# Mixer weight hi/lo split done in quarters during the previous step's matmuls, with the adaLN steps rescheduled and the rope tables loaded earlier

A Trainium2 kernel in raw Bass, reviewed for correctness before it was run.

## The reference

~~~python
import jax, jax.numpy as jnp
from jax import lax
import numpy as np
D_MODEL = 1024
BATCH = 1
SEQ = 512
DEPTH = 2
GRID_W = 64
CTX_LEN = 256
HEAD_DIM = 128
N_Q_HEADS = 4
N_KV_HEADS = 2
ATTN_WIDTH = N_Q_HEADS * HEAD_DIM
KV_WIDTH = N_KV_HEADS * HEAD_DIM
CONV_WIDTH = D_MODEL - ATTN_WIDTH
SHORT_CONV_K = 3
IN_PROJ_WIDTH = ATTN_WIDTH + 2 * KV_WIDTH + 3 * CONV_WIDTH
PROJ_SPLITS = (ATTN_WIDTH,
               ATTN_WIDTH + KV_WIDTH,
               ATTN_WIDTH + 2 * KV_WIDTH,
               ATTN_WIDTH + 2 * KV_WIDTH + CONV_WIDTH,
               ATTN_WIDTH + 2 * KV_WIDTH + 2 * CONV_WIDTH)
Q_BLOCK = 128
ROPE_THETA = 10000.0
POOL_WINDOWS = (2, 4, 8, 16)
N_POOL_GROUPS = len(POOL_WINDOWS)
POOL_GROUP = D_MODEL // N_POOL_GROUPS
D_FF = 2816
FFN_CONV_K = 3
N_MOD = 6
EPS = 1e-6
N_EVEN = (DEPTH + 1) // 2
N_ODD = DEPTH // 2
kernel_name = "hybrid_gqa_shortconv_pool_convglu_dit"
def rms_norm(x, gain):
    xf = x.astype(jnp.float32)
    y = xf * lax.rsqrt(jnp.mean(xf * xf, axis=-1, keepdims=True) + EPS)
    return (y * gain.astype(jnp.float32)).astype(x.dtype)
def modulate(h, shift, scale):
    return h * (1.0 + scale) + shift
def dwconv_centred(h, w):
    k = w.shape[0]
    p = k // 2
    n = h.shape[1]
    hp = jnp.pad(h, ((0, 0), (p, p), (0, 0)))
    return sum(hp[:, j:j + n] * w[j] for j in range(k))
def axial_rope_tables(rows):
    row_ids = jnp.repeat(jnp.arange(rows), GRID_W).astype(jnp.float32)
    col_ids = jnp.tile(jnp.arange(GRID_W), rows).astype(jnp.float32)
    axis_dim = HEAD_DIM // 2
    inv_freq = jnp.power(ROPE_THETA, -jnp.arange(0, axis_dim, 2, dtype=jnp.float32) / axis_dim)
    ang = jnp.stack([row_ids[:, None] * inv_freq, col_ids[:, None] * inv_freq], axis=1)
    return jnp.cos(ang), jnp.sin(ang)
def apply_axial_rope(x, cos, sin):
    b, n, h, d = x.shape
    xr = x.reshape(b, n, h, 2, 2, d // 4)
    x1, x2 = xr[..., 0, :], xr[..., 1, :]
    c = cos[None, :, None].astype(x.dtype)
    s = sin[None, :, None].astype(x.dtype)
    out = jnp.stack([x1 * c - x2 * s, x2 * c + x1 * s], axis=-2)
    return out.reshape(b, n, h, d)
def gqa_softmax(qg, k, v):
    scores = jnp.einsum('bqkgd,btkd->bkgqt', qg, k).astype(jnp.float32) * (HEAD_DIM ** -0.5)
    p = jax.nn.softmax(scores, axis=-1).astype(v.dtype)
    return jnp.einsum('bkgqt,btkd->bqkgd', p, v)
def latent_attention(q, k_lat, v_lat, k_ctx, v_ctx):
    b, n, hq, hd = q.shape
    g = hq // N_KV_HEADS
    k_all = jnp.concatenate([k_ctx, k_lat], axis=1)
    v_all = jnp.concatenate([v_ctx, v_lat], axis=1)
    nblk = n // Q_BLOCK
    qb = q.reshape(b, nblk, Q_BLOCK, N_KV_HEADS, g, hd).transpose(1, 0, 2, 3, 4, 5)
    out = lax.map(lambda qblk: gqa_softmax(qblk, k_all, v_all), qb)
    return out.transpose(1, 0, 2, 3, 4, 5).reshape(b, n, hq * hd)
def context_attention(q, k, v):
    b, n, hq, hd = q.shape
    qg = q.reshape(b, n, N_KV_HEADS, hq // N_KV_HEADS, hd)
    return gqa_softmax(qg, k, v).reshape(b, n, hq * hd)
def split_projection(p, q_gain, k_gain):
    b, n, _ = p.shape
    q, k, v, gate_b, gate_c, x_in = jnp.split(p, PROJ_SPLITS, axis=-1)
    q = rms_norm(q.reshape(b, n, N_Q_HEADS, HEAD_DIM), q_gain)
    k = rms_norm(k.reshape(b, n, N_KV_HEADS, HEAD_DIM), k_gain)
    v = v.reshape(b, n, N_KV_HEADS, HEAD_DIM)
    return q, k, v, gate_b, gate_c, x_in
def even_mixer(a_lat, a_ctx, cos, sin, w_in, q_gain, k_gain, conv_w, w_out, with_ctx_out):
    b, lc, _ = a_ctx.shape
    if with_ctx_out:
        cq, ck, cv, cgb, cgc, cxin = split_projection(a_ctx @ w_in, q_gain, k_gain)
    else:
        ckv = a_ctx @ w_in[:, ATTN_WIDTH:ATTN_WIDTH + 2 * KV_WIDTH]
        ck, cv = jnp.split(ckv, 2, axis=-1)
        ck = rms_norm(ck.reshape(b, lc, N_KV_HEADS, HEAD_DIM), k_gain)
        cv = cv.reshape(b, lc, N_KV_HEADS, HEAD_DIM)
    q, k, v, gate_b, gate_c, x_in = split_projection(a_lat @ w_in, q_gain, k_gain)
    q = apply_axial_rope(q, cos, sin)
    k = apply_axial_rope(k, cos, sin)
    attn = latent_attention(q, k, v, ck, cv)
    conv = gate_b * dwconv_centred(gate_c * x_in, conv_w)
    y_lat = jnp.concatenate([attn, conv], axis=-1) @ w_out
    y_ctx = None
    if with_ctx_out:
        c_attn = context_attention(cq, ck, cv)
        c_conv = cgb * dwconv_centred(cgc * cxin, conv_w)
        y_ctx = jnp.concatenate([c_attn, c_conv], axis=-1) @ w_out
    return y_lat, y_ctx
def pool_mixer(h, pool_w, pool_scale):
    b, n, d = h.shape
    hf = h.astype(jnp.float32)
    cs = jnp.pad(jnp.cumsum(hf, axis=1), ((0, 0), (1, 0), (0, 0)))
    t = jnp.arange(n)
    groups = []
    for gi, w in enumerate(POOL_WINDOWS):
        lo = jnp.clip(t - w // 2, 0, n)
        hi = jnp.clip(t + w - w // 2, 0, n)
        sl = slice(gi * POOL_GROUP, (gi + 1) * POOL_GROUP)
        csg = cs[:, :, sl]
        mean = (csg[:, hi] - csg[:, lo]) / (hi - lo).astype(jnp.float32)[None, :, None]
        groups.append(mean - hf[:, :, sl])
    pooled = jnp.stack(groups, axis=2).astype(h.dtype)
    mixed = jnp.einsum('bngc,gce->bnge', pooled, pool_w).reshape(b, n, d)
    return mixed * pool_scale
def conv_glu(h, w_up, conv_w, conv_b, w_down):
    gate, val = jnp.split(h @ w_up, 2, axis=-1)
    gate = dwconv_centred(gate, conv_w) + conv_b
    return (jax.nn.silu(gate) * val) @ w_down
def setup_inputs(seed: int = 0) -> dict:
    key = jax.random.key(seed)
    ks = jax.random.split(key, 24)
    f32 = jnp.float32
    nrm = lambda k, shape, s: jax.random.normal(k, shape, f32) * s
    d = D_MODEL
    return {
        "x": nrm(ks[0], (BATCH, SEQ, d), 1.0),
        "c": nrm(ks[1], (BATCH, d), 1.0),
        "ctx": nrm(ks[2], (BATCH, CTX_LEN, d), 1.0),
        "c_ctx": nrm(ks[3], (d,), 1.0),
        "ada_w": nrm(ks[4], (DEPTH, d, N_MOD * d), 0.5 * d ** -0.5),
        "ada_b": nrm(ks[5], (DEPTH, N_MOD * d), 0.02),
        "mix_norm": 1.0 + nrm(ks[6], (DEPTH, d), 0.02),
        "ffn_norm": 1.0 + nrm(ks[7], (DEPTH, d), 0.02),
        "even_w_in": nrm(ks[8], (N_EVEN, d, IN_PROJ_WIDTH), d ** -0.5),
        "even_q_gain": 1.0 + nrm(ks[9], (N_EVEN, HEAD_DIM), 0.02),
        "even_k_gain": 1.0 + nrm(ks[10], (N_EVEN, HEAD_DIM), 0.02),
        "even_conv_w": nrm(ks[11], (N_EVEN, SHORT_CONV_K, CONV_WIDTH), SHORT_CONV_K ** -0.5),
        "even_w_out": nrm(ks[12], (N_EVEN, ATTN_WIDTH + CONV_WIDTH, d), (ATTN_WIDTH + CONV_WIDTH) ** -0.5),
        "odd_pool_w": nrm(ks[13], (N_ODD, N_POOL_GROUPS, POOL_GROUP, POOL_GROUP), POOL_GROUP ** -0.5),
        "odd_pool_scale": 1.0 + nrm(ks[14], (N_ODD, d), 0.02),
        "ffn_w_up": nrm(ks[15], (DEPTH, d, 2 * D_FF), d ** -0.5),
        "ffn_conv_w": nrm(ks[16], (DEPTH, FFN_CONV_K, D_FF), FFN_CONV_K ** -0.5),
        "ffn_conv_b": nrm(ks[17], (DEPTH, D_FF), 0.02),
        "ffn_w_down": nrm(ks[18], (DEPTH, D_FF, d), D_FF ** -0.5),
    }
def reference(x, c, ctx, c_ctx, ada_w, ada_b, mix_norm, ffn_norm, even_w_in, even_q_gain, even_k_gain,
              even_conv_w, even_w_out, odd_pool_w, odd_pool_scale, ffn_w_up, ffn_conv_w, ffn_conv_b, ffn_w_down):
    b, n, d = x.shape
    rows = n // GRID_W
    cos, sin = axial_rope_tables(rows)
    silu_c = jax.nn.silu(c)
    silu_cc = jax.nn.silu(c_ctx)
    h_ctx = ctx
    for l in range(DEPTH):
        ctx_later = any(j % 2 == 0 for j in range(l + 1, DEPTH))
        need_ctx = (l % 2 == 0) or ctx_later
        mod_lat = (silu_c @ ada_w[l] + ada_b[l])[:, None, :]
        sh1, sc1, g1, sh2, sc2, g2 = jnp.split(mod_lat, N_MOD, axis=-1)
        a_lat = modulate(rms_norm(x, mix_norm[l]), sh1, sc1)
        if need_ctx:
            mod_ctx = (silu_cc @ ada_w[l] + ada_b[l])[None, None, :]
            csh1, csc1, cg1, csh2, csc2, cg2 = jnp.split(mod_ctx, N_MOD, axis=-1)
            a_ctx = modulate(rms_norm(h_ctx, mix_norm[l]), csh1, csc1)
        if l % 2 == 0:
            e = l // 2
            y_lat, y_ctx = even_mixer(a_lat, a_ctx, cos, sin, even_w_in[e], even_q_gain[e], even_k_gain[e],
                                      even_conv_w[e], even_w_out[e], ctx_later)
        else:
            o = l // 2
            y_lat = pool_mixer(a_lat, odd_pool_w[o], odd_pool_scale[o])
            y_ctx = pool_mixer(a_ctx, odd_pool_w[o], odd_pool_scale[o]) if ctx_later else None
        x = x + g1 * y_lat
        f_lat = modulate(rms_norm(x, ffn_norm[l]), sh2, sc2)
        x = x + g2 * conv_glu(f_lat, ffn_w_up[l], ffn_conv_w[l], ffn_conv_b[l], ffn_w_down[l])
        if ctx_later:
            h_ctx = h_ctx + cg1 * y_ctx
            f_ctx = modulate(rms_norm(h_ctx, ffn_norm[l]), csh2, csc2)
            h_ctx = h_ctx + cg2 * conv_glu(f_ctx, ffn_w_up[l], ffn_conv_w[l], ffn_conv_b[l], ffn_w_down[l])
    return x
_drawn_inputs = setup_inputs
def setup_inputs(seed=0):
    import zlib
    import numpy as np
    out = dict(_drawn_inputs(seed))
    spreads = {}
    factors = {'ctx': 7.528,
     'c_ctx': 2.768,
     'mix_norm': 5.342,
     'ffn_norm': 34.449,
     'even_q_gain': 64.0,
     'even_k_gain': 64.0,
     'odd_pool_scale': 64.0,
     'ffn_conv_b': 50.305}
    for name, (base, spread) in spreads.items():
        noise = np.random.default_rng([zlib.crc32(name.encode()), seed]).standard_normal(out[name].shape)
        drawn = base * np.exp(spread * noise) if base else spread * noise
        out[name] = __import__('jax').numpy.asarray(drawn.astype(out[name].dtype))
    for name, factor in factors.items():
        out[name] = (out[name] * factor).astype(out[name].dtype)
    return out
~~~

## The kernel before

This version passed the check below.

Parts that the change does not touch are left out, as marked.

~~~python
import numpy as np
import concourse.bass as bass
from concourse import mybir
from contextlib import ExitStack
from typing import NamedTuple
P = 128
D, SEQ, CTX = 1024, 512, 256
KT = D // P
TT = SEQ // P
HQ, HKV, HD = 4, 2, 128
KEYS = CTX + SEQ
JT = KEYS // P
FF = 2816
FT = FF // P
PARTS = [(0, 8), (8, 8), (16, 6)]
WINDOWS = (2, 4, 8, 16)
PAD = 8
EPS = 1e-6
GRID_W = 64
THETA = 10000.0
W_IN_COLS = [0, 512, 768, 256, 1536, 2048, 1024, 1792, 2304, 1280]
OUT0 = 10
FFN_SLOTS = FT + 4 * len(PARTS)
FFN_N = [OUT0 + 4, OUT0 + 4 + FFN_SLOTS + 1]
POOL_N = OUT0 + 4 + FFN_SLOTS
N_SLOTS = FFN_N[1] + FFN_SLOTS
ADA_SLOTS = 8
ADA_RING = 3
W_BEFORE = [2, 3]
C_C, C_CC, C_ADAB, C_MIXN, C_FFNN, C_POOL, C_QG, C_KG, C_ECW = 0, 8, 16, 112, 128, 144, 152, 153, 154
C_ROWS = [128, 38, 88, 88]
# ... lines 32 to 34 left out
def c_fcb(layer):
    return 256 + 128 * layer + 3 * FT
def last_gen(n):
    if n == 0:
        return 6
    if n == 1:
        return 8
    return n + 8 if n < POOL_N else n + 11
def mixer_schedule():
    s = []
    attention = {}
    for h in range(HQ):
        t0 = 15 * h
        for q in range(4):
            attention.setdefault(t0 + 2 * q, []).append(("sc", h, q))
            attention.setdefault(t0 + 2 * q + 2, []).insert(0, ("pn", h, q))
        for j in range(JT):
            attention.setdefault(t0 + 9 + j, []).extend([("tr", h, j)] + ([("pv", h, j - 1)] if j else []))
        attention.setdefault(t0 + 15, []).extend([("pv", h, JT - 1), ("o", h)])
    head_tiles = {
        1: {2: [("st", 0)], 3: [("st", 1)], 5: [("rot", 0)], 6: [("rot", 1), ("qf", 0)], 7: [("qf", 1)]},
        2: {0: [("st", 2), ("st", 3)], 1: [("st", 4), ("qf", 2)], 3: [("rot", 3)], 4: [("rot", 4), ("qf", 3)],
            5: [("qf", 4)]},
        4: {0: [("st", 5)], 1: [("st", 6)], 5: [("rot", 5)], 6: [("rot", 6), ("qf", 5)], 7: [("qf", 6)]}}
    ada_slots = {3: 0, 4: 1, 6: 2, 7: 3, 9: 4, 10: 5, 12: 6, 13: 7}
    conv = {5: ("cvc", 0), 6: ("cvb", 0), 8: ("cvc", 1), 9: ("cvb", 1)}
    for n in range(OUT0 + 4):
        for k in range(8):
            s.extend(attention.get(8 * (n - 3) + k, []))
            s.append(("mm", n, k))
            s.extend(head_tiles.get(n, {}).get(k, []))
            if k == 4 and n in ada_slots:
                s.append(("ada", ada_slots[n]))
        s.append(("ev", n))
        if n < OUT0 + 3:
            s.append(("sp", n + 2))
        if n in conv:
            s.append(conv[n])
    return s
MIX = mixer_schedule()
T_USE = {u: i for i, u in enumerate(u for u in MIX if u[0] in ("ada", "tr") or u[0] in ("st", "rot") and u[1] >= 5)}
T_FFN0 = len(T_USE)
T_OUT = T_FFN0 + 12
T_READY = {u: i for i, u in enumerate(u for u in T_USE if u[0] != "ada")}
AUX_USE = {u: i + 2 for i, u in enumerate(u for u in MIX if u[0] in ("st", "rot") and u[1] < 5)}
AUX_NORM = [1, 2 + len(AUX_USE), 3 + len(AUX_USE), 4 + len(AUX_USE)]
SC_USE = {u: i for i, u in enumerate(u for u in MIX if u[0] == "sc")}
ROTS = [u for u in MIX if u[0] == "rot"]
ADA0 = 8
ADA1 = 12
BY_POOL = (6, 7)
POOL_ORDER = BY_POOL + tuple(range(6))
class Slot(NamedTuple):
    n: object
# ... lines 89 to 93 left out
START = [("tokens", 0), ("tokens", 1), ("ada", 0), ("tokens", 2), ("ada", 1), ("tokens", 3), ("ada", 2),
         ("tokens", 4), ("tokens", 5), ("ada", 3), ("ada", 4), ("ada", 5), ("ada", 6), ("ada", 7)]
def slot_at(n0, i=0, u=0):
    g0 = last_gen(n0)
    return Slot(n0 + u + 2 * i, (n0 + u) % 2, (n0 + u) // 2 + i, g0 + u + 2 * i, (g0 + u) % 2, (g0 + u) // 2 + i)
def build(nc, x, c, ctx, c_ctx, ada_w, ada_b, mix_norm, ffn_norm, w_in, q_gain, k_gain, conv_w, w_out,
          pool_w, pool_scale, w_up, fconv_w, fconv_b, w_down, ident_d, perm_d, rope_d, edge_counts_d, out):
    f32, f32r = mybir.dt.float32, mybir.dt.float32r
    ALU, ACT, AX = mybir.AluOpType, mybir.ActivationFunctionType, mybir.AxisListType
    with ExitStack() as stack:
        def sb(name, shape, dt=f32):
            return stack.enter_context(nc.sbuf_tensor(name, shape, dt))
        def sem(name):
            return stack.enter_context(nc.semaphore(name))
# ... lines 108 to 110 left out
        QK = HQ * SEQ + HKV * KEYS
# ... lines 112 to 136 left out
        ctx_t = [cb[:, :, :].rearrange("p a (b t) -> p (a b) t", b=2),
                 tbl[:, 2:4, :].rearrange("p a (b t) -> p (a b) t", b=2)]
        stage = tmp[:, :, :].rearrange("p (a b) t -> p a (b t)", b=2)
        p_t = tmp[:, :, :].rearrange("p a t -> p (a t)").rearrange("p (q k) -> p q k", q=4)
        ss, rstd, sq, nt = tmp[:, 0, :], tmp[:, 1, :], tmp[:, 2:4, :], tmp[:, 4:6, :]
        ada_flat = ada_raw[:, :, :].rearrange("p a b -> p (a b)")
        WP = SEQ + 2 * PAD
        tbl_flat = tbl[:, :, :].rearrange("p a t -> p (a t)")
        apads = [ada_flat[:, 0:WP], ada_flat[:, WP:2 * WP], tbl_flat[:, 0:WP], tbl_flat[:, WP:2 * WP]]
        dve_win = [ada_flat[:, 2 * WP:3 * WP], cb[:, :, :].rearrange("p a t -> p (a t)")[:, 0:WP]]
        pool_win = [tbl_flat[:, 2 * WP:3 * WP], acc[:, :, :].rearrange("p a t -> p (a t)")[:, 0:WP]]
        edge_counts = tbl_flat[:, 3 * WP:3 * WP + 16 * len(WINDOWS)].rearrange("p (g a t) -> p g a t", a=2, t=8)
        edge = small[:, :].rearrange("p (a t) -> p a t", t=8)
        pair = [stack.enter_context(nc.psum_tensor(f"pair{i}", [P, 2, SEQ], f32)) for i in range(2)]
        pS = stack.enter_context(nc.psum_tensor("pS", [P, 2, SEQ], f32))
        pT = stack.enter_context(nc.psum_tensor("pT", [P, SEQ], f32))
        pO = stack.enter_context(nc.psum_tensor("pO", [P, SEQ], f32))
        aux = [pS[:, 0, :], pS[:, 1, :], pO[:, :]]
        s_flat = pS[:, :, :].rearrange("p a t -> p (a t)")[:, 0:KEYS]
        const_loaded, rows_loaded, rope_loaded = sem("const_loaded"), sem("rows_loaded"), sem("rope_loaded")
        x_loaded = [sem(f"x_loaded{i}") for i in range(3)]
        w_loaded = [sem(f"w_loaded{i}") for i in range(2)]
        ada_loaded = [sem(f"ada_loaded{i}") for i in range(2)]
        count_loaded = sem("count_loaded")
        rows_zero, set_up = sem("rows_zero"), sem("set_up")
        mm_done = sem("mm_done")
        evac = [sem(f"evac{i}") for i in range(2)]
        ada_mm = sem("ada_mm")
        w_hi_done, w_split = sem("w_hi_done"), sem("w_split")
        t_ready, t_read = sem("t_ready"), sem("t_read")
        aux_ready = sem("aux_ready")
        aux_read = [sem(f"aux_read{i}") for i in range(3)]
        prod_done = sem("prod_done")
        acc_done = sem("acc_done")
        ada_ready = sem("ada_ready")
        ada3_loaded, row_copied, ada_cols = sem("ada3_loaded"), sem("row_copied"), sem("ada_cols")
        silu_done, mods_done, gains_done = sem("silu_done"), sem("mods_done"), sem("gains_done")
        ctx_ss, ctx_std, ctx_scaled = sem("ctx_ss"), sem("ctx_std"), sem("ctx_scaled")
        ctxa_full, ctxa_half, ctxa_ready = sem("ctxa_full"), sem("ctxa_half"), sem("ctxa_ready")
        sq_ready, ss_added = sem("sq_ready"), sem("ss_added")
        n_ready, a_half, a_ready = sem("n_ready"), sem("a_half"), sem("a_ready")
        pad_ready, pool_full = sem("pad_ready"), sem("pool_full")
        win_seq, win_summed = sem("win_seq"), sem("win_summed")
        qsq_ready, qn_ready, q_full, q_half, q_done = (
            sem("qsq_ready"), sem("qn_ready"), sem("q_full"), sem("q_half"), sem("q_done"))
        v_half = sem("v_half")
        s_ready, s_max, s_read, p_ready = sem("s_ready"), sem("s_max"), sem("s_read"), sem("p_ready")
        pt_half, pv_done, o_half, o_read = sem("pt_half"), sem("pv_done"), sem("o_half"), sem("o_read")
# ... lines 185 to 190 left out
        def aux_wait(eng, u):
            if u >= 3:
                eng.wait_ge(aux_read[u % 3], u // 3)
        ada_slot = [w_raw[:, 1, :], ada_flat, w_raw[:, 0, :]]
        ada_slot_loaded = [w_loaded[1], ada3_loaded, w_loaded[0]]
        ada_row_bank = [pT, pO]
# ... lines 197 to 246 left out
        FINAL_N = N_SLOTS - 4
        block = stack.enter_context(nc.Block())
        @block.sync
        def _(sp):
            sp.dma_start(ident[:], ident_d).then_inc(const_loaded, 16)
            sp.wait_ge(rows_zero, 1)
            stage_rows = acc[:, 0, :].rearrange("p (a b) -> p a b", a=4)
            def rows(t, r, src):
                n = src.shape[0]
                sp.dma_start(stage_rows[r:r + n, t, :], src).then_inc(rows_loaded, 16)
                return r + n
            r = rows(0, 0, c.rearrange("a (k p) -> (a k) p", p=P))
            r = rows(0, r, c_ctx.rearrange("(k p) -> k p", p=P))
            r = rows(0, r, ada_b.rearrange("l (k p) -> (l k) p", p=P))
            rows(0, r, mix_norm.rearrange("l (k p) -> (l k) p", p=P))
            r = rows(1, 0, ffn_norm.rearrange("l (k p) -> (l k) p", p=P))
            r = rows(1, r, pool_scale.rearrange("l (k p) -> (l k) p", p=P))
            r = rows(1, r, q_gain)
            r = rows(1, r, k_gain)
            rows(1, r, conv_w.rearrange("e t (k p) -> (e t k) p", p=P))
            for l in range(2):
                r = rows(2 + l, 0, fconv_w[l].rearrange("t (k p) -> (t k) p", p=P))
                rows(2 + l, r, fconv_b[l:l + 1].rearrange("a (k p) -> (a k) p", p=P))
            ada_v = ada_w[0].rearrange("(k p) n -> p k n", p=P)
            def load(r, src):
                nk = src.shape[1]
                for k in (0, nk // 2):
                    sp.dma_start(w_raw[:, r, k * 256:(k + nk // 2) * 256].rearrange("p (k n) -> p k n", n=256),
                                 src[:, k:k + nk // 2, :]).then_inc(w_loaded[r], 16)
            for kind, i in START:
                if kind == "tokens":
                    if i >= 3:
                        sp.wait_ge(mm_done, i - 2)
                    src = x[0, i * P:(i + 1) * P, :] if i < TT else ctx[0, (i - TT) * P:(i - TT + 1) * P, :]
                    sp.dma_start(stage[:, i % 3, :], src).then_inc(x_loaded[i % 3], 16)
                else:
                    if i >= ADA_RING:
                        sp.wait_ge(ada_mm, i - ADA_RING + 1)
                    for k in (0, 2):
                        sp.dma_start(ada_slot[i % ADA_RING][:, k * 512:(k + 2) * 512]
                                     .rearrange("p (k n) -> p k n", n=512),
                                     ada_v[:, i % 2 * 4 + k:i % 2 * 4 + k + 2, i // 2 * 512:(i // 2 + 1) * 512])\
                            .then_inc(ada_slot_loaded[i % ADA_RING], 16)
            sp.wait_ge(set_up, 1)
            sp.dma_start(perm, perm_d).then_inc(rope_loaded, 16)
            sp.dma_start(tbl[:, 0:2, :], rope_d.rearrange("p (a t) -> p a t", a=2)).then_inc(rope_loaded, 16)
            in_v = w_in[0].rearrange("(k p) n -> p k n", p=P)
            out_v = w_out[0].rearrange("(k p) n -> p k n", p=P)
            for n in range(OUT0 + 4):
                if n < 2:
                    sp.wait_ge(ada_mm, 6 + n)
                else:
                    sp.wait_ge(w_split, n - 1)
                src = in_v[:, :, W_IN_COLS[n]:W_IN_COLS[n] + 256] if n < OUT0 else \
                    out_v[:, :, (n - OUT0) * 256:(n - OUT0 + 1) * 256]
                load(n % 2, src)
            for l in range(2):
                n0 = FFN_N[l]
                up_v = w_up[l].rearrange("(k p) (g j n) -> p k g j n", p=P, g=2, j=FT)
                down_v = w_down[l].rearrange("(j p) (s n) -> p j s n", p=P, n=256)
                for j0, nk in PARTS:
                    def up(i):
                        for u in range(2):
                            s = slot_at(n0, i, u)
                            sp.wait_ge(w_split, s.n - 1)
                            for g in range(2):
                                sp.dma_start(w_raw[:, s.r, :].rearrange("p (k g n) -> p k g n", k=KT, g=2)[:, :, g, :],
                                             up_v[:, :, g, j0 + 2 * i + u, :]).then_inc(w_loaded[s.r], 16)
                    pairs(sp, nk // 2, up)
                    n0 += nk
                    def down(i):
                        for u in range(2):
                            s = slot_at(n0, i, u)
                            sp.wait_ge(w_split, s.n - 1)
                            load(s.r, down_v[:, j0:j0 + nk, 2 * i + u, :])
                    pairs(sp, 2, down)
                    n0 += 4
                if l == 0:
                    sp.wait_ge(w_split, POOL_N - 1)
                    load(POOL_N % 2, pool_w[0].rearrange("g (t p) n -> p (g t) n", p=P))
                    sp.dma_start(tbl_flat[:, 3 * WP:3 * WP + 16 * len(WINDOWS)], edge_counts_d)\
                        .then_inc(count_loaded, 16)
            out_v2 = out[0].rearrange("(b p) (m n) -> p m b n", p=P, n=P)
            for m in range(KT):
                sp.wait_ge(t_read, T_OUT + m + 1)
                sp.dma_start(out_v2[:, m], tmp[:, m % 2, :].rearrange("p (b n) -> p b n", b=TT))\
                    .then_inc(out_sent[m % 2], 16)
            for i in range(2):
                sp.wait_ge(out_sent[i], 16 * KT // 2)
        @block.gpsimd
        def _(pool):
# ... lines 338 to 391 left out
        def _(pe):
# ... lines 393 to 399 left out
            def step(s, idx, k, nk, rhs_h, rhs_l, ready=None):
                if idx == 0:
                    pe.wait_ge(w_split, s.n + 1)
                    pe.wait_ge(evac[s.gr], 2 * s.gh)
                if ready is not None:
# ... lines 405 to 409 left out
                if idx == nk - 1:
                    ins.then_inc(mm_done, 1)
            pe.wait_ge(set_up, 1)
            pe.wait_ge(const_loaded, 16)
            pe.wait_ge(rows_loaded, 16 * 13)
# ... lines 415 to 417 left out
            def token_tile(i):
# ... lines 419 to 423 left out
                for kt in range(KT):
                    ins = nc.tensor.transpose(pair[i % 2][:, kt // 4, kt % 4 * P:(kt % 4 + 1) * P],
                                              stage[:, i % 3, kt * P:(kt + 1) * P], ident[:])
                ins.then_inc(mm_done, 1)
            def ada_rows(s):
                b = s // 2
# ... lines 430 to 460 left out
            def in_mm(n, k):
                s = slot_at(n)
                if n == 2:
                    if k >= 6:
                        return
                    if k == 0:
                        pe.wait_ge(w_split, n + 1)
                        pe.wait_ge(*bank_evacuated(9))
                    if k == 4:
# ... lines 470 to 478 left out
                    if k in (3, 5):
                        ins.then_inc(mm_done, 1)
                elif n == 1:
                    lat = s._replace(g=7, gr=1, gh=3)
                    step(lat, k, k, KT, a_hi[:, k, :], a_lo[:, k, :])
                    if k == KT - 1:
                        pe.wait_ge(ctxa_ready, KT)
                        pe.wait_ge(*bank_evacuated(8))
                        for m in range(2):
                            for kt in range(KT):
                                at = kt * 256 + m * P
                                ins = product(pair[0][:, 0, m * CTX:(m + 1) * CTX], w_hi[:, s.r, at:at + P],
                                              w_lo[:, s.r, at:at + P], ctxa_hi[:, kt, :], ctxa_lo[:, kt, :],
                                              kt == 0, kt == KT - 1)
                        ins.then_inc(mm_done, 1)
                elif n < OUT0:
                    step(s, k, k, KT, a_hi[:, k, :], a_lo[:, k, :], (a_ready, k + 1) if n == 0 else None)
# ... lines 496 to 511 left out
            for unit in MIX:
# ... lines 513 to 524 left out
                elif kind == "rot":
                    if unit == ROTS[0]:
                        pe.wait_ge(rope_loaded, 32)
                    pe.wait_ge(qn_ready, ROTS.index(unit) + 1)
                    if unit in AUX_USE:
# ... lines 530 to 570 left out
            def out_transposes(m):
                pe.wait_ge(*bank_done(slot_at(FINAL_N + m // 2), m % 2))
                pe.wait_ge(t_read, T_OUT + m)
                for b in range(TT):
# ... lines 575 to 577 left out
            for l in range(2):
# ... lines 579 to 604 left out
                if l == 0:
                    pe.wait_ge(ss_added, 3 * KT)
                    stat(AUX_NORM[2], ss)
                    pe.wait_ge(w_split, POOL_N + 1)
                    r = POOL_N % 2
                    for t in range(4):
                        g = POOL_N + 8 + t
                        pe.wait_ge(*bank_evacuated(g))
                        for kk in range(2):
                            k = 2 * t + kk
                            pe.wait_ge(a_ready, 2 * KT + k + 1)
                            for m in range(2):
                                at = k * 256 + m * P
                                ins = product(pair[g % 2][:, m, :], w_hi[:, r, at:at + P], w_lo[:, r, at:at + P],
                                              a_hi[:, k, :], a_lo[:, k, :], kk == 0, kk == 1)
                        ins.then_inc(mm_done, 1)
                    pe.wait_ge(ss_added, 4 * KT)
                    stat(AUX_NORM[3], ss)
            for m in (6, 7):
                out_transposes(m)
        @block.scalar
        def _(act):
            def hi_of_slot(s):
                act.wait_ge(w_loaded[s.r], 32 * (W_BEFORE[s.r] + s.half + 2))
                act.wait_ge(mm_done, s.g + 1)
                nc.scalar.activation(w_hi[:, s.r, :], w_raw[:, s.r, :], ACT.Copy).then_inc(w_hi_done, 1)
            def hi_of_first(n):
                act.wait_ge(w_loaded[n], 32 * (W_BEFORE[n] + 1))
                nc.scalar.activation(w_hi[:, n, :], w_raw[:, n, :], ACT.Copy).then_inc(w_hi_done, 1)
            def square(norm, k, final):
                act.wait_ge(*final)
                f = norm * KT + k
                if f >= 2:
                    act.wait_ge(ss_added, f - 1)
                nc.scalar.activation(sq[:, k % 2, :], xT[:, k, :], ACT.Square).then_inc(sq_ready, 1)
            def norm_std(norm):
                u = AUX_NORM[norm]
                act.wait_ge(aux_ready, u + 1)
                nc.scalar.activation(rstd, aux[u % 3], ACT.Sqrt, bias=eps[:, 0:1], scale=1.0 / D)\
                    .then_inc(aux_read[u % 3], 1)
            def norm_tiles(norm, shift, ks):
                for k in ks:
                    act.wait_ge(n_ready, norm * KT + k + 1)
                    nc.scalar.activation(a_hi[:, k, :], nt[:, k % 2, :], ACT.Identity,
                                         bias=shift[:, k:k + 1]).then_inc(a_half, 1)
            act.wait_ge(aux_ready, 1)
            nc.scalar.activation(col[:, :], aux[0], ACT.Copy).then_inc(aux_read[0], 1)
            act.wait_ge(aux_read[0], 1)
            nc.scalar.activation(silu_c[:, :], col[:, 0:16], ACT.Silu).then_inc(silu_done, 1)
            def tokens_out(i, dst):
                act.wait_ge(mm_done, i + 1)
                nc.scalar.activation(dst, pair[i % 2][:, 0, :].rearrange("p (k t) -> p k t", k=4), ACT.Copy)\
                    .then_inc(evac[i % 2], 1)
            def copy_rows(b):
                act.wait_ge(ada_mm, 2 * b + 2)
                if b >= 2:
                    act.wait_ge(ada_cols, b - 1)
                nc.scalar.activation(acc[0:2, b % 2, :], ada_row_bank[b % 2][0:2, :], ACT.Copy)\
                    .then_inc(row_copied, 1)
            for i in range(TT):
                tokens_out(i, xT[:, 0:4, i * P:(i + 1) * P])
            copy_rows(0)
            act.wait_ge(set_up, 1)
            for i in range(2):
                act.wait_ge(x_loaded[(TT + i) % 3], 32)
# ... lines 670 to 689 left out
            for k in range(KT):
                act.wait_ge(ctxa_full, k + 1)
                nc.scalar.activation(ctxa_hi[:, k, :], ctx_t[k // 4][:, k % 4, :], ACT.Copy).then_inc(ctxa_half, 1)
            def q_evac(i, g, b, n):
                act.wait_ge(mm_done, g + 1)
                if i >= 5:
                    act.wait_ge(ctxa_ready, KT)
                elif i >= 3:
                    act.wait_ge(q_done, i - 2)
                nc.scalar.activation(q_sq(i), pair[g % 2][:, b, :], ACT.Square).then_inc(qsq_ready, 1)
                nc.scalar.activation(q_raw(i), pair[g % 2][:, b, :], ACT.Copy).then_inc(evac[g % 2], n)
            def evac_in(n):
                s = slot_at(n)
# ... lines 703 to 706 left out
                elif n == 2:
                    for g, b, j in ((9, 0, 2), (9, 1, 4), (10, 0, 0)):
                        act.wait_ge(mm_done, g + 1)
                        nc.scalar.activation(v_hi[:, j:j + 2, :],
                                             pair[g % 2][:, b, :].rearrange("p (a n) -> p a n", a=2), ACT.Copy)\
                            .then_inc(v_half, 1)
                elif n == 1:
                    q_evac(2, 8, 0, 2)
                    q_evac(3, 7, 0, 1)
                    q_evac(4, 7, 1, 1)
                elif n in (4, 7):
                    act.wait_ge(mm_done, s.g + 1)
                    if n == 4:
                        act.wait_ge(q_done, 7)
                    for v in range(2):
                        nc.scalar.activation(tbl[:, 2 + v, :], pair[s.gr][:, v, :], ACT.Copy).then_inc(evac[s.gr], 1)
                elif n >= OUT0:
                    for v in range(2):
                        square(1, 2 * (n - OUT0) + v, bank_done(s, v))
            for unit in MIX:
                kind = unit[0]
                if kind == "ev":
                    evac_in(unit[1])
                elif kind == "sp":
                    hi_of_slot(slot_at(unit[1] - 2))
                elif kind == "st":
                    act.wait_ge(*stat_ready(unit))
                    nc.scalar.activation(q_sq(unit[1]), stat_bank(unit), ACT.Sqrt, bias=eps[:, 0:1],
                                         scale=1.0 / HD).then_inc(stat_read(unit)[0], 1)
                elif kind == "qf":
                    i = unit[1]
                    act.wait_ge(q_full, i + 1)
                    nc.scalar.activation(q_view(qk_hi, i), q_src(i), ACT.Copy).then_inc(q_half, 1)
                elif kind == "sc":
                    _, h, q = unit
                    su = SC_USE[unit]
                    act.wait_ge(s_max, su + 1)
                    if q == 0 and h:
                        act.wait_ge(t_ready, T_READY[("tr", h - 1, JT - 1)] + 1)
                    nc.scalar.activation(p_t[:, q, :], s_flat, ACT.Exp, bias=sm[:, q, 0:1], scale=HD ** -0.5,
                                         accum_out=sm[:, q, 1:2]).then_inc(s_read, 1)
                elif kind == "tr":
                    _, h, j = unit
                    act.wait_ge(t_ready, T_READY[unit] + 1)
                    if h * JT + j >= 2:
                        act.wait_ge(pv_done, h * JT + j - 1)
                    nc.scalar.activation(h_hi[:, 8 + j % 2, :], pT[:, :], ACT.Copy).then_inc(pt_half, 1)
                elif kind == "o":
                    h = unit[1]
                    act.wait_ge(pv_done, JT * (h + 1))
                    nc.scalar.activation(h_hi[:, h, :], pO[:, :], ACT.Copy).then_inc(o_half, 1)
                elif kind == "cvc":
                    s = slot_at(5 + 3 * unit[1])
                    for v in range(2):
                        ct = 2 * unit[1] + v
# ... lines 762 to 779 left out
            for l in range(2):
# ... lines 781 to 787 left out
                for part, (j0, nk) in enumerate(PARTS):
                    q0 = l * FT + j0
                    def up(i):
                        for u in range(2):
                            s = slot_at(n0, i, u)
                            q, jj, v = q0 + u + 2 * i, j0 + u + 2 * i, (q0 + u) % 2
                            act.wait_ge(mm_done, s.g + 1)
                            nc.scalar.activation(cb[:, v, :], pair[s.gr][:, 0, :], ACT.Identity,
                                                 bias=col[:, bass.ds(c_fcb(l) + jj, 1)],
# ... lines 797 to 801 left out
                            act.wait_ge(*bank_done(s, 1))
                            nc.scalar.activation(h_hi[:, 2 * i + u, :], cb[:, v, :], ACT.Copy).then_inc(hh_ready, 1)
                            hi_of_slot(s)
                    pairs(act, nk // 2, up)
                    n0 += nk
                    final = part == 2
                    def out_copy(m):
                        act.wait_ge(t_ready, len(T_READY) + m + 1)
                        if m >= 2:
                            act.wait_ge(out_sent[m % 2], 16 * (m // 2))
                        nc.scalar.activation(tmp[:, m % 2, :], pT[:, :], ACT.Copy).then_inc(t_read, 1)
                    def down(i):
                        for u in range(2):
# ... lines 815 to 825 left out
                if l == 0:
                    norm_std(2)
                    for i in range(4):
                        pad_row(i)
                    hi_of_slot(slot_at(POOL_N - 1))
                    for k in range(KT):
                        act.wait_ge(pool_full, k + 1)
                        nc.scalar.activation(a_hi[:, k, :], pooled(k), ACT.Copy).then_inc(a_half, 1)
                        if k + 4 < KT:
                            pad_row(k + 4)
                    for t in range(4):
                        g = POOL_N + 8 + t
                        for v in range(2):
                            square(3, 2 * t + v, (evac[g % 2], 2 * (g // 2) + v + 1))
        @block.vector
        def _(dve):
            steps = [0]
            def chain(ins):
                steps[0] += 1
                ins.then_inc(dve_seq, 1)
                dve.wait_ge(dve_seq, steps[0])
            def lo(dst, full, hi):
                return nc.vector.tensor_tensor(dst, full, hi.bitcast(f32), ALU.subtract)
            def lo_of_slot(n, r):
                dve.wait_ge(w_hi_done, n + 1)
                lo(w_lo[:, r, :], w_raw[:, r, :], w_hi[:, r, :]).then_inc(w_split, 1)
            def lo_next(s):
                lo_of_slot(s.n + 2, s.r)
            def residual(dst, s, v, factor, old):
                if v == 0:
                    dve.wait_ge(mm_done, s.g + 1)
                nc.vector.scalar_tensor_tensor(out=dst, in0=pair[s.gr][:, v, :], scalar=factor, in1=old,
                                               op0=ALU.mult, op1=ALU.add).then_inc(evac[s.gr], 1)
            def add_square(norm, k):
                f = norm * KT + k
                dve.wait_ge(sq_ready, f + 1)
                if k == 0:
                    nc.vector.tensor_copy(ss, sq[:, 0, :]).then_inc(ss_added, 1)
                else:
                    dve.wait_ge(ss_added, f)
                    nc.vector.tensor_tensor(ss, ss, sq[:, k % 2, :], ALU.add).then_inc(ss_added, 1)
            def rms_inverse(norm):
                u = AUX_NORM[norm]
                dve.wait_ge(aux_read[u % 3], u // 3 + 1)
                chain(nc.vector.reciprocal(rstd, rstd))
# ... lines 871 to 898 left out
            nc.vector.memset(gp[:, :, :], 0.0)
            nc.vector.memset(eps[:, :], EPS).then_inc(set_up, 1)
            def tokens_out(i, dst):
                dve.wait_ge(mm_done, i + 1)
                dve.wait_ge(*half_evacuated(i))
                nc.vector.tensor_copy(dst, pair[i % 2][:, 1, :].rearrange("p (k t) -> p k t", k=4))\
# ... lines 905 to 938 left out
            def evac_in(n):
                s = slot_at(n)
                if n == 2:
                    for i, (g, b, j, inc) in enumerate(((9, 0, 2, 1), (9, 1, 4, 1), (10, 0, 0, 2))):
                        dve.wait_ge(v_half, i + 1)
                        lo(v_lo[:, j:j + 2, :], pair[g % 2][:, b, :].rearrange("p (a n) -> p a n", a=2),
                           v_hi[:, j:j + 2, :]).then_inc(evac[g % 2], inc)
                elif n in (5, 8):
                    before = slot_at(n - 1)
                    dve.wait_ge(mm_done, s.g + 1)
                    for v in range(2):
                        dve.wait_ge(*bank_done(before, v))
                        nc.vector.tensor_tensor(gp[:, v, 1:1 + SEQ], pair[s.gr][:, v, :], tbl[:, 2 + v, :], ALU.mult)\
                            .then_inc(evac[s.gr], 1)
                elif n in (6, 9):
                    dve.wait_ge(mm_done, s.g + 1)
                    for v in range(2):
                        nc.vector.tensor_tensor(cb[:, v, :], cb[:, v, :], pair[s.gr][:, v, :], ALU.mult)\
                            .then_inc(evac[s.gr], 1)
                elif n >= OUT0:
                    for v in range(2):
                        m = 2 * (n - OUT0) + v
                        residual(xT[:, m, :], s, v, mod[:, 0, G1 + m:G1 + m + 1], xT[:, m, :])
                    for v in range(2):
                        add_square(1, 2 * (n - OUT0) + v)
            for unit in MIX:
                kind = unit[0]
                if kind == "ada":
                    at = 16 + 4 * unit[1]
                    ada_columns(unit[1], mod[:, 0, at:at + 4], col[:, C_ADAB + at:C_ADAB + at + 4])
                elif kind == "ev":
                    evac_in(unit[1])
                elif kind == "sp":
                    lo_of_slot(unit[1], unit[1] % 2)
                elif kind == "st":
                    i = unit[1]
                    dve.wait_ge(*stat_read(unit))
                    chain(nc.vector.reciprocal(q_sq(i), q_sq(i)))
                    g = C_KG if i in (2, 3, 4) else C_QG
                    nc.vector.scalar_tensor_tensor(out=q_raw(i), in0=q_raw(i), scalar=col[:, g:g + 1], in1=q_sq(i),
                                                   op0=ALU.mult, op1=ALU.mult)\
                        .then_inc(q_full if i == 2 else qn_ready, 1)
                elif kind == "rot":
                    i = unit[1]
                    dve.wait_ge(*stat_ready(unit))
                    nc.vector.tensor_tensor(q_sq(i), stat_bank(unit), tbl[:, 1, :], ALU.mult)\
                        .then_inc(stat_read(unit)[0], 1)
                    chain(nc.vector.tensor_tensor(q_raw(i), q_raw(i), tbl[:, 0, :], ALU.mult))
                    nc.vector.tensor_tensor(q_raw(i), q_raw(i), q_sq(i), ALU.add).then_inc(q_full, 1)
                elif kind == "qf":
                    i = unit[1]
                    dve.wait_ge(q_half, i + 1)
                    lo(q_view(qk_lo, i), q_src(i), q_view(qk_hi, i)).then_inc(q_done, 1)
                elif kind == "sc":
                    q = unit[2]
# ... lines 994 to 1003 left out
                elif kind == "tr":
                    _, h, j = unit
                    dve.wait_ge(pt_half, h * JT + j + 1)
                    lo(h_lo[:, 8 + j % 2, :], pT[:, :], h_hi[:, 8 + j % 2, :]).then_inc(t_read, 1)
                elif kind == "o":
                    h = unit[1]
                    dve.wait_ge(o_half, h + 1)
                    lo(h_lo[:, h, :], pO[:, :], h_hi[:, h, :]).then_inc(o_read, 1)
                elif kind == "cvc":
                    for tap, at in ((0, 0), (2, 2)):
# ... lines 1014 to 1020 left out
                elif kind == "cvb":
                    for v in range(2):
                        ct = 2 * unit[1] + v
                        dve.wait_ge(y_half, ct + 1)
                        lo(h_lo[:, 4 + ct, :], cb[:, v, :], h_hi[:, 4 + ct, :]).then_inc(cv_ready, 1)
            def window_mean(k):
                if k in BY_POOL:
# ... lines 1028 to 1046 left out
            def pooled_lo(k):
                dve.wait_ge(a_half, 2 * KT + k + 1)
                lo(a_lo[:, k, :], pooled(k), a_hi[:, k, :]).then_inc(a_ready, 1)
            for l in range(2):
                n0 = FFN_N[l]
# ... lines 1052 to 1055 left out
                for part, (j0, nk) in enumerate(PARTS):
                    q0 = l * FT + j0
                    def up(i):
                        for u in range(2):
# ... lines 1060 to 1076 left out
                            dve.wait_ge(hh_ready, q + 1)
                            lo(h_lo[:, 2 * i + u, :], cb[:, v, :], h_hi[:, 2 * i + u, :]).then_inc(h_ready, 1)
                            lo_next(s)
                    pairs(dve, nk // 2, up)
# ... lines 1081 to 1133 left out
_INS = ["x", "c", "ctx", "c_ctx", "ada_w", "ada_b", "mix_norm", "ffn_norm", "even_w_in", "even_q_gain",
        "even_k_gain", "even_conv_w", "even_w_out", "odd_pool_w", "odd_pool_scale", "ffn_w_up", "ffn_conv_w",
        "ffn_conv_b", "ffn_w_down"]
def shape_constants():
# ... lines 1138 to 1150 left out
    return {"ident": ident, "perm": perm, "rope": rope, "edge_counts": np.ascontiguousarray(np.tile(inv, (P, 1)))}
def kernel(**inputs):
# ... lines 1153 to 1159 left out
    for name, a in given.items():
        a = np.ascontiguousarray(a)
        arrays[f"in_{name}_dram"] = a
        args.append(nc.dram_tensor(f"in_{name}_dram", a.shape, _mybir.dt.from_np(a.dtype), kind="ExternalInput").ap())
    args.append(nc.dram_tensor("out_0_dram", (1, SEQ, D), _mybir.dt.float32, kind="ExternalOutput").ap())
# ... lines 1165 to 1168 left out
~~~

## The change

Each mixer weight slot is split into its f32r high part and its remainder before its matmuls can start. The split used to be one large ScalarE copy and one large VectorE subtract at the end of a step. It now runs as four 512-column quarters placed between the matmuls of the preceding step, so that TensorE finds the next slot ready. The modulation-column units move to new places in the schedule, and the permutation and rope tables are loaded in a gap of the start-up DMA stream.

~~~diff
--- before.py
+++ after.py
@@ -55,20 +55,20 @@
         1: {2: [("st", 0)], 3: [("st", 1)], 5: [("rot", 0)], 6: [("rot", 1), ("qf", 0)], 7: [("qf", 1)]},
         2: {0: [("st", 2), ("st", 3)], 1: [("st", 4), ("qf", 2)], 3: [("rot", 3)], 4: [("rot", 4), ("qf", 3)],
             5: [("qf", 4)]},
         4: {0: [("st", 5)], 1: [("st", 6)], 5: [("rot", 5)], 6: [("rot", 6), ("qf", 5)], 7: [("qf", 6)]}}
-    ada_slots = {3: 0, 4: 1, 6: 2, 7: 3, 9: 4, 10: 5, 12: 6, 13: 7}
+    ada_steps = {(2, 0): 0, (3, 4): 1, (5, 0): 2, (6, 4): 3, (8, 0): 4, (9, 4): 5, (11, 4): 6, (13, 0): 7}
     conv = {5: ("cvc", 0), 6: ("cvb", 0), 8: ("cvc", 1), 9: ("cvb", 1)}
     for n in range(OUT0 + 4):
         for k in range(8):
             s.extend(attention.get(8 * (n - 3) + k, []))
             s.append(("mm", n, k))
             s.extend(head_tiles.get(n, {}).get(k, []))
-            if k == 4 and n in ada_slots:
-                s.append(("ada", ada_slots[n]))
+            if (n, k) in ada_steps:
+                s.append(("ada", ada_steps[n, k]))
+            if n and k % 2 == 0:
+                s.append(("sp", n + 1, k // 2))
         s.append(("ev", n))
-        if n < OUT0 + 3:
-            s.append(("sp", n + 2))
         if n in conv:
             s.append(conv[n])
     return s
 MIX = mixer_schedule()
@@ -162,8 +162,9 @@
         mm_done = sem("mm_done")
         evac = [sem(f"evac{i}") for i in range(2)]
         ada_mm = sem("ada_mm")
         w_hi_done, w_split = sem("w_hi_done"), sem("w_split")
+        w_quarter = sem("w_quarter")
         t_ready, t_read = sem("t_ready"), sem("t_read")
         aux_ready = sem("aux_ready")
         aux_read = [sem(f"aux_read{i}") for i in range(3)]
         prod_done = sem("prod_done")
@@ -273,8 +274,12 @@
                 for k in (0, nk // 2):
                     sp.dma_start(w_raw[:, r, k * 256:(k + nk // 2) * 256].rearrange("p (k n) -> p k n", n=256),
                                  src[:, k:k + nk // 2, :]).then_inc(w_loaded[r], 16)
             for kind, i in START:
+                if (kind, i) == ("ada", 4):
+                    sp.wait_ge(set_up, 1)
+                    sp.dma_start(perm, perm_d).then_inc(rope_loaded, 16)
+                    sp.dma_start(tbl[:, 0:2, :], rope_d.rearrange("p (a t) -> p a t", a=2)).then_inc(rope_loaded, 16)
                 if kind == "tokens":
                     if i >= 3:
                         sp.wait_ge(mm_done, i - 2)
                     src = x[0, i * P:(i + 1) * P, :] if i < TT else ctx[0, (i - TT) * P:(i - TT + 1) * P, :]
@@ -286,11 +291,8 @@
                         sp.dma_start(ada_slot[i % ADA_RING][:, k * 512:(k + 2) * 512]
                                      .rearrange("p (k n) -> p k n", n=512),
                                      ada_v[:, i % 2 * 4 + k:i % 2 * 4 + k + 2, i // 2 * 512:(i // 2 + 1) * 512])\
                             .then_inc(ada_slot_loaded[i % ADA_RING], 16)
-            sp.wait_ge(set_up, 1)
-            sp.dma_start(perm, perm_d).then_inc(rope_loaded, 16)
-            sp.dma_start(tbl[:, 0:2, :], rope_d.rearrange("p (a t) -> p a t", a=2)).then_inc(rope_loaded, 16)
             in_v = w_in[0].rearrange("(k p) n -> p k n", p=P)
             out_v = w_out[0].rearrange("(k p) n -> p k n", p=P)
             for n in range(OUT0 + 4):
                 if n < 2:
@@ -630,8 +632,15 @@
                 nc.scalar.activation(w_hi[:, s.r, :], w_raw[:, s.r, :], ACT.Copy).then_inc(w_hi_done, 1)
             def hi_of_first(n):
                 act.wait_ge(w_loaded[n], 32 * (W_BEFORE[n] + 1))
                 nc.scalar.activation(w_hi[:, n, :], w_raw[:, n, :], ACT.Copy).then_inc(w_hi_done, 1)
+            def hi_quarter(n, c):
+                if c == 0:
+                    act.wait_ge(w_loaded[n % 2], 32 * (W_BEFORE[n % 2] + n // 2 + 1))
+                    act.wait_ge(mm_done, last_gen(n - 2) + 1)
+                part = slice(c * 512, (c + 1) * 512)
+                nc.scalar.activation(w_hi[:, n % 2, part], w_raw[:, n % 2, part], ACT.Copy)\
+                    .then_inc(w_hi_done if c == 3 else w_quarter, 1)
             def square(norm, k, final):
                 act.wait_ge(*final)
                 f = norm * KT + k
                 if f >= 2:
@@ -727,9 +736,9 @@
                 kind = unit[0]
                 if kind == "ev":
                     evac_in(unit[1])
                 elif kind == "sp":
-                    hi_of_slot(slot_at(unit[1] - 2))
+                    hi_quarter(unit[1], unit[2])
                 elif kind == "st":
                     act.wait_ge(*stat_ready(unit))
                     nc.scalar.activation(q_sq(unit[1]), stat_bank(unit), ACT.Sqrt, bias=eps[:, 0:1],
                                          scale=1.0 / HD).then_inc(stat_read(unit)[0], 1)
@@ -848,8 +857,17 @@
                 return nc.vector.tensor_tensor(dst, full, hi.bitcast(f32), ALU.subtract)
             def lo_of_slot(n, r):
                 dve.wait_ge(w_hi_done, n + 1)
                 lo(w_lo[:, r, :], w_raw[:, r, :], w_hi[:, r, :]).then_inc(w_split, 1)
+            def lo_quarter(n, c):
+                part = slice(c * 512, (c + 1) * 512)
+                if c == 3:
+                    dve.wait_ge(w_hi_done, n + 1)
+                else:
+                    dve.wait_ge(w_quarter, 3 * (n - 2) + c + 1)
+                ins = lo(w_lo[:, n % 2, part], w_raw[:, n % 2, part], w_hi[:, n % 2, part])
+                if c == 3:
+                    ins.then_inc(w_split, 1)
             def lo_next(s):
                 lo_of_slot(s.n + 2, s.r)
             def residual(dst, s, v, factor, old):
                 if v == 0:
@@ -968,9 +986,9 @@
                     ada_columns(unit[1], mod[:, 0, at:at + 4], col[:, C_ADAB + at:C_ADAB + at + 4])
                 elif kind == "ev":
                     evac_in(unit[1])
                 elif kind == "sp":
-                    lo_of_slot(unit[1], unit[1] % 2)
+                    lo_quarter(unit[1], unit[2])
                 elif kind == "st":
                     i = unit[1]
                     dve.wait_ge(*stat_read(unit))
                     chain(nc.vector.reciprocal(q_sq(i), q_sq(i)))
~~~

## The check

The check is the build for the chip, then a run in the instruction-level simulator with its race detector on. The run must end, and the outputs must be finite and agree with the reference within bounds. The ways it can end:

A. it passes
B. a data race: two accesses to the same memory (SBUF, PSUM or DRAM) that nothing orders, a PSUM bank conflict among them
C. a semaphore race: a wait that different increments can meet, or an increment or clear that is not ordered with a wait and can change what the wait sees
D. deadlock or hang: instructions wait on each other for ever, whether the build finds the cycle, the simulator stops, or the run times out
E. NaN or inf turns up in an output or on the way
F. wrong values: finite, but they differ from the reference by more than the check allows
G. a read of memory that was never written or still holds another tile's data, or an access out of bounds
H. the build refuses the kernel: no space, an operand or instruction that the hardware rules do not allow, or a check of the builder such as low-precision accumulation
I. the chip stops the program with an error

## The review, before the run

**Set of slots.** The old list gave `("sp", n + 2)` for n = 0..12, which is slots 2..14. The new list gives `("sp", n + 1, k // 2)` for n = 1..13 at k = 0, 2, 4, 6. That is the same slots, four quarters each. 4 × 512 = 2048 columns covers the whole slot.

**Overwriting `w_hi`/`w_lo` while TensorE reads.** Slot n+1 shares its ring half with slot n-1. `hi_quarter` waits `mm_done >= last_gen(n - 2) + 1` with n the slot being split.
- Slot 2 waits for 7 (generation 6).
- Slot 3 waits for 9, so the context product of generation 8 is included.
- Slot 4 waits for 11, the k = 5 increment of step 2.
- Slot 14 waits for 21.

These match the old `s.g + 1`. Quarters 1–3 follow in ScalarE program order. VectorE inherits the order through `w_quarter` or `w_hi_done`.

**Load counts.** `32 * (W_BEFORE + n // 2 + 1)` equals the old `half + 2` of slot n-2. Slot 2 waits for 128 and slot 14 for 320. SP reloads `w_raw` after `w_split >= n - 1`, which the last quarter raises.

**`w_quarter`.** ScalarE adds three per slot, 39 in all. VectorE waits for `3 * (n - 2) + c + 1`; slot 2 uses 1..3 and slot 3 uses 4..6. `w_hi_done` still reaches n+1 per slot, starting from 2 after the two first slots.

**Remainder quarters without an increment.** `lo_quarter` signals only for c == 3. TensorE's reads and the next DMA therefore rely on VectorE completing in order. The passing version already relies on this in `rot`. There `q_sq(i)` is written, and only the following `chain` instruction is awaited before `q_sq(i)` is read.

**Deadlock.** Engines that walk `MIX` do so in list order. Quarter 0 at (n, 0) needs step n-1's matmuls and a load released by the split of slot n-1; both come earlier. TensorE's `w_split >= n + 2` at step n+1 is met by quarter 3 at (n, 6). Slot 15 is outside the changed units, and slot 14 stays ahead of it.

**Modulation units.** `T_USE` and `T_READY` are computed from `MIX`, so the pT waits follow the new places. Unit 0 remains the first pT use. TensorE is already past `a_ready` in step 0, which needs the shift and scale rows, so the row copies out of pT have finished. Results land earlier than before, and `G1` is read only from step 10. At (2, 0) TensorE and VectorE may stall on the GpSimd accumulation. A cycle would require GpSimd to wait for something after (2, 0), and no shown line suggests that.

**Rope and permutation load (least trusted).** SP formerly issued these after the `ada_mm >= 5` wait of ada 7. Now only `rows_zero`, `ada_mm >= 1`, `mm_done >= 3` and `set_up` precede them. The context tokens have just been requested, so their squares and scaling can still be running.
- `tbl[:, 2:4]` holds a context half, but the DMA writes only `tbl[:, 0:2]`, so these are disjoint.
- `perm` is a view of another buffer. The `set_up` increment right after `memset(gp...)` suggests that it lies inside `gp`, where `set_up` is the needed order.
- If the discarded output of the context squares went to `tbl[:, 0:2]`, this would be a race. The shown views place context data in `cb`, `tbl[:, 2:4]` and `tmp` only.
- `set_up` cannot block, because TensorE needs it before its first transpose.
- Consumers still wait `rope_loaded` for 32.

**Numerics and legality.** The copies and subtracts per element are the same as before, and the slices are aligned. One more semaphore is within the limit. The parameter `c` shadows the input only inside the helpers.

Chances: A 0.69, B 0.15, C 0.02, D 0.06, E 0.01, F 0.03, G 0.01, H 0.02, I 0.01.

Forecast: A

## The result

The version passed the check.

## Which parts matter

Each of these was run through the same check:

- the change without its part at lines 277 to 277 (from `if kind == "tokens":`) of the kernel before: deadlocked ("DeadlockException: Deadlock detected! / simulate(): machine quiescent with 23 timeline(s) still parked — deadlock: /   core 0 I-110: parked on SemWait { wait: SyncWait { sync_type: semaphore, id: 118, ant_name: Some("w_split"), wait_mode: sem_ge_imm, wait_value: Some(3), wait_reg: None }, receive_overhead_ns: 0 }")
- the change without its part at lines 852 to 972 (from `def lo_next(s):`) of the kernel before: deadlocked ("DeadlockException: Deadlock detected! / simulate(): machine quiescent with 23 timeline(s) still parked — deadlock: /   core 0 I-113: parked on SemWait { wait: SyncWait { sync_type: semaphore, id: 118, ant_name: Some("w_split"), wait_mode: sem_ge_imm, wait_value: Some(3), wait_reg: None }, receive_overhead_ns: 0 }")

## Why

**The split is signalled quarter by quarter, and a run shows this matters.** ScalarE raises `w_quarter` for quarters 0 to 2 and `w_hi_done` for quarter 3. VectorE waits `3 * (n - 2) + c + 1` or `n + 1` to match: slot 2 uses 1, 2, 3 and slot 3 uses 4, 5, 6.

The part from `def lo_next(s):` holds `lo_quarter` and, by its line range, VectorE's dispatch as well. Without it each quarter unit calls `lo_of_slot`, and the run deadlocks. In `MIX` order:
- VectorE's first unit for slot 2 is at (1, 0) and waits `w_hi_done >= 3`.
- ScalarE raises that only with quarter 3 at (1, 6), after `("qf", 0)` at the same k.
- `qf` 0 waits `q_full >= 1`, which VectorE raises in `("rot", 0)` at (1, 5), behind its own parked wait.

That closes a cycle between the two engines. The printed wait is for `w_split` 3. It fits SP's `sp.wait_ge(w_split, n - 1)` at n = 4, which is a victim. TensorE has the same wait value at step 2, but it stops earlier, at `pe.wait_ge(qn_ready, ...)` for `rot` 0. The message does not name the engine.

**The rope and permutation load.** The part at line 277 now holds the only two increments of `rope_loaded`. Without it that run deadlocks too. TensorE's `pe.wait_ge(rope_loaded, 32)` before `rot` 0 never passes, VectorE waits in `rot` 0, and ScalarE waits in `qf` 0. Quarter 3 of slot 2 is never reached, and SP stands again at `w_split` 3. The instruction numbers I-110 and I-113 differ by three, the removed wait and two DMAs, which agrees with this reading.

That run shows the loads are needed. That they are not too early rests on the race detector finding nothing in the full version, and on `sp.wait_ge(set_up, 1)`. The DMA writes `tbl[:, 0:2, :]`, while the second context half is `tbl[:, 2:4, :]`. Dropping the `set_up` wait is not run. What `perm` aliases does not appear in the printed code.

**`w_hi` and `w_lo` are used again while TensorE works.** Slot n shares a half with slot n - 2. `act.wait_ge(mm_done, last_gen(n - 2) + 1)` gives 7 for slot 2, 9 for slot 3, 11 for slot 4 and 21 for slot 14. The `+ 1` makes the count include the last product of slot n - 2.

**`w_raw` is not reloaded too early.** `32 * (W_BEFORE[n % 2] + n // 2 + 1)` is 128 for slot 2 and 320 for slot 14, as before the change. From slot 2 on, SP reloads only after `w_split`, which for slots 2 to 14 quarter 3 alone raises. Raising it with every quarter would release the load and the matmuls early (not run).

**Modulation units.** `T_USE` and `T_READY` are rebuilt from `MIX`, so the pT waits follow the new places. No run with these units back in their old places is shown, and GpSimd's side is left out.

**Not settled.** Quarters 0 to 2 of `w_lo` have no increment of their own; readers rely on VectorE finishing in order. The full version passed the race detector with this.

## On a chip

The pass leaves open whether quarter 3's increment of `w_split` also proves on silicon that the three earlier `w_lo` quarters have landed. The Trainium skill, "VectorE: DVE Perf Modes", measured that the next VectorE instruction can read the tail of a preceding write stale when no semaphore stands between, but nothing shown tests this cross-engine case.

## The review in hindsight

The forecast was right. The steps that supported it were matching `w_quarter` and `w_hi_done` counts slot by slot and checking the waits at the step boundaries in `MIX` order. The place named as least trusted, the early rope load, was clean.

The deadlock paragraph has one real gap. It says "Engines that walk `MIX` do so in list order" and checks only the loads and the step boundaries. It does not look at what stands between the quarters of one step. In step 1, `rot` 0 and `qf` 0 lie between the first and last quarter of slot 2. VectorE must therefore get past quarters 0 to 2 on signals raised before `qf` 0. The per-quarter semaphore provides that, and the run without `lo_quarter` deadlocks. The code before any run showed it: `head_tiles[1]` next to `if n and k % 2 == 0`.

## What to carry to other kernels

When one long operation is cut into pieces interleaved with other work, and the consuming engine must get past a piece before the producing engine can reach its last one, give the consuming engine a signal for that piece. If the first piece waits for the last one's signal, a cycle closes as soon as the producing engine, before its last piece, waits for something the consuming engine does after that first wait, as in the run without `lo_quarter`.

When a load moves, check that its increments still occur exactly once and that every earlier condition its old place gave is still met or not needed. In a deadlock report, the first wait printed may be a victim, so walk each engine's list to its own first blocked wait.
